# A change to a kernel

A Trainium2 kernel in raw Bass. Each change is traced through the code before it is run; then its result is given, and at the end why.

## The inputs

From the reference program:

~~~python
D_MODEL = 2048
BATCH = 1
SEQ = 256
DEPTH = 1
N_META = 16
CONV_W = D_MODEL // 2
N_CONV_GROUPS = 16
CONV_K = 3
RWKV_W = D_MODEL // 2
HEAD_N = 64
N_RWKV_HEADS = RWKV_W // HEAD_N
DECAY_LORA = 96
AAA_LORA = 96
GATE_LORA = 256
D_FF = 5632
FFN_K = 3
RMS_EPS = 1e-6
GN_EPS = 64e-5
DECAY_SCALE = math.exp(-0.5)
CONV_COLS = 3 * CONV_W
RWKV_COLS = 3 * RWKV_W + DECAY_LORA + AAA_LORA + GATE_LORA
IN_COLS = CONV_COLS + RWKV_COLS
N_MIXERS = 4
HEAD_DIM = 64
N_HEADS = D_MODEL // HEAD_DIM
N_KV_HEADS = N_HEADS // 4
GQA_GROUP = N_HEADS // N_KV_HEADS
WINDOW = 128
Q_BLOCK = 128
DIFF_HEADS = D_MODEL // (2 * HEAD_DIM)
DIFF_V_DIM = 2 * HEAD_DIM
HGRN_HEAD_DIM = 128
HGRN_HEADS = D_MODEL // HGRN_HEAD_DIM
HGRN_CHUNK = 64
IDX_HEADS = 16
IDX_DIM = 64
TOPK_MAX = 256
CONV_WIDTH = 3
NUM_BUCKETS = 32
MAX_DISTANCE = 128
N_SWA = len(range(0, DEPTH, N_MIXERS))
N_DIFF = len(range(1, DEPTH, N_MIXERS))
N_HGRN = len(range(2, DEPTH, N_MIXERS))
SWA_IN = sum(SWA_SPLITS)
def setup_inputs(seed=0):
    out = dict(first_inputs(seed))
    for name, value in second_inputs(seed + 1).items():
        if name != "x":
            out[name + "_2"] = value
    return out
def setup_inputs(seed=0):
    import zlib
    import numpy as np
    out = dict(_drawn_inputs(seed))
    spreads = {}
    factors = {'w_decay_up': 8.0, 'k_k': 7.489, 'ln_x_b': 3.223, 'swa_sinks_2': 5.346}
    for name, (base, spread) in spreads.items():
        noise = np.random.default_rng([zlib.crc32(name.encode()), seed]).standard_normal(out[name].shape)
        drawn = base * np.exp(spread * noise) if base else spread * noise
        out[name] = __import__('jax').numpy.asarray(drawn.astype(out[name].dtype))
    for name, factor in factors.items():
        out[name] = (out[name] * factor).astype(out[name].dtype)
    return out
~~~

## The kernel

This version passes the check below. Parts that the changes do not touch are left out, as marked.

~~~python
import math
from contextlib import ExitStack
import numpy as np
import concourse.bass as bass
from concourse import mybir
F32 = mybir.dt.float32
F32R = mybir.dt.float32r
ALU = mybir.AluOpType
ACT = mybir.ActivationFunctionType
P = 128
D = 2048
KT = D // P
SEQ = 256
N_META = 16
L = SEQ + N_META
D_FF = 5632
# ... lines 17 to 27 left out
LG = SEQ + 2
TG = L - LG
TU = L - SEQ
PROJECTIONS = [("w_in", 13, 8), ("w_out", 4, 8), ("gate_up", 22, 8), ("down", 4, 22),
               ("in2", 6, 8), ("out2", 4, 8), ("up2", 22, 8), ("down2", 4, 22)]
FIRST, GROUPS, CHUNKS = {}, {}, {}
_n = 0
for _name, _g, _c in PROJECTIONS:
    FIRST[_name], GROUPS[_name], CHUNKS[_name] = _n, _g, _c
# ... lines 37 to 49 left out
C = 64
# ... lines 51 to 94 left out
    def add(self):
        self.n = self.n + 1
        return self.n
    def enter(self, i, first, per_turn):
        self.start, self.per_turn = self.n, per_turn
# ... lines 100 to 102 left out
def program(nc, d):
    with ExitStack() as ctx:
# ... lines 105 to 118 left out
        wh = persistent("wh", [P, RING, 2, 512], F32R)
        wl = persistent("wl", [P, RING, 2, 512], F32R)
        vec = persistent("vec", [P, N_VEC])
        ident = persistent("ident", [P, P])
        ones = persistent("ones", [P, P])
        bones = persistent("bones", [P, P])
        rstd = persistent("rstd", [P, L])
        rstd_post = persistent("rstd_post", [P, L])
        LENT = base[0] - 4 * L
        sq = persistent("sq", [P, 2, L])
        sq_sum = persistent("sq_sum", [P, L])
        sq_last = persistent("sq_last", [P, 4, L])
# ... lines 131 to 134 left out
        sums = persistent("sums", [P, 2, 2])
        partial, spread = sums[:, 0], sums[:, 1]
        warmed = gn_eps
        R = base[0]
# ... lines 139 to 146 stand in the diff
        ych = region("ych", [P, RT, LG], 82816, F32R)
        ycl = region("ycl", [P, RT, LG], 91072, F32R)
        cum = region("cum", [P, RT, L], 99328)
        pe1 = region("pe1", [P, RT, C + 1], 108032)
# ... lines 151 to 196 left out
        gt = region("gt", [P, 4, LG], 52224)
        cv = region("cv", [P, 4, SEQ], 56352)
        sg = region("sg", [P, 4, SEQ], 60448)
        ut = region("ut", [P, 4, SEQ], 64544)
# ... lines 201 to 227 left out
        ps = ctx.enter_context(nc.psum_tensor("ps", [P, 8, 512], F32))
# ... lines 229 to 237 left out
        x_high, x_low, h_ready = sem("x_high"), sem("x_low"), sem("h_ready")
        sq_ready, sq_added = sem("sq_ready"), sem("sq_added")
        last_sq, gained, eps_ready = sem("last_sq"), sem("gained"), sem("eps_ready")
# ... lines 241 to 243 left out
        group_read = sem("group_read")
        cv_ready, sg_ready, av_ready, act_high, act_low = (sem("cv_ready"), sem("sg_ready"), sem("av_ready"),
                                                           sem("act_high"), sem("act_low"))
        dve_step, z_edge_zero = sem("dve_step"), sem("z_edge_zero")
# ... lines 248 to 274 left out
        ups_ready = sem("ups_ready")
# ... lines 276 to 281 left out
        G0, n = {}, 0
        for name, groups, _ in PROJECTIONS:
            G0[name] = n
# ... lines 285 to 288 left out
        def over(ap, tiles):
            return ap.unsqueeze(1).broadcast_to([ap.shape[0], tiles, ap.shape[1]])
        SUMS = [("w_in", L), ("w_out", LG), ("gate_up", LG), ("down", SEQ),
                ("in2", SEQ), ("out2", SEQ), ("up2", SEQ)]
        SUM = {name: s for s, (name, _) in enumerate(SUMS)}
        TOKENS = dict(SUMS)
# ... lines 295 to 301 stand in the diff
            if name in OUTPUTS:
                return [(0, 0, 0, n)]
            first = min(n, 512 - n)
            return [(0, n, 0, first)] + ([(1, n, first, n - first)] if first < n else [])
        def x_halves(name):
            if name == "up2":
                return x2[:, :, 0], x2[:, :, 1]
            if name == "gate_up":
                return xh[:, :, TG:L], xl[:, :, TG:L]
            return xh, xl
        def token_parts(name):
            parts = -(-TOKENS[name] // P)
            m = TOKENS[name] // parts
            return [(b, m * b, m) for b in range(parts)]
        root_column, inverse_column = root[:, 0:3], root[:, 4:7]
        XSPLIT = {"w_in": 0, "gate_up": 1, "in2": 2, "up2": 3}
        PAIRS = D_FF // 512
# ... lines 319 to 344 left out
        def _(sp):
# ... lines 346 to 352 left out
            for name, groups, chunks in PROJECTIONS:
                weights = d[name]
                first = FIRST[name]
                if first == 0:
# ... lines 357 to 368 left out
                    for n in range(RING, 4 * RING):
# ... lines 370 to 374 left out
                        for dst, src, sem_of in later[0:2]:
                            sp.dma_start(dst[:], d[src]).then_inc(sem_of, 16)
                        later = later[2:]
                        if n == 3 * RING - 1:
                            sp.dma_start(vec[:, KT:N_VEC], d["vec"][:, KT:N_VEC]).then_inc(vec_rest, 16)
# ... lines 380 to 389 left out
        def _(pool):
# ... lines 391 to 395 left out
            pool.memset(sq_last[:, 0, 0:P], 1.0).then_inc(spare_ready, 1)
            pool.wait_ge(eps_ready, 2)
            for s, (name, n) in enumerate(SUMS):
                q0 = SQ0[name]
                def add(k, slot):
                    pool.wait_ge(sq_ready, q0 + k + 1)
                    pool.wait_ge(sq_added, q0 + k)
                    pool.tensor_tensor(sq_sum[:, 0:n], sq_sum[:, 0:n], sq[:, slot, 0:n], ALU.add).then_inc(sq_added, 1)
# ... lines 404 to 414 stand in the diff
                    pool.wait_ge(nsinks_ready, 1)
                    for i in range(N_PAIRS):
                        first = 8 * (i // 4) + i % 4
                        if i >= 2:
# ... lines 419 to 421 left out
                if s:
                    continue
# ... lines 424 to 439 left out
        def _(act):
            def high(n, slot):
                if not isinstance(n, int):
                    act.wait_ge(landed[slot], (n - slot) * (16 // RING) + 16)
                    act.wait_ge(chunk_used, n - (RING - 1))
                else:
                    act.wait_ge(landed[slot], 16 * (n // RING + 1))
                    if n >= RING:
                        act.wait_ge(chunk_used, n - RING + 1)
                act.activation(wh[:, slot], raw[:, slot], ACT.Copy).then_inc(high_ready, 1)
            def highs(first, count, slot=0):
                if isinstance(first, int):
                    count = clamp(first, count)
                for c in range(count):
                    high(first + c, (slot + c) % RING)
            def clamp(first, count):
                return max(0, min(count, N_CHUNKS - first))
            def square(src, index, n):
                if index >= 2:
                    act.wait_ge(sq_added, index - 1)
                act.activation(sq[:, index % 2, 0:n], src, ACT.Square).then_inc(sq_ready, 1)
            def take_root(name):
                act.wait_ge(ss_done, SUM[name] + 1)
                if name in OUTPUTS:
# ... lines 464 to 468 left out
                    act.wait_ge(row_again, OUTPUTS.index(name) + 1)
# ... lines 470 to 474 left out
            def x_tile(name, k, t0, gain):
                n = TOKENS[name]
                act.activation(x_halves(name)[0][:, k, 0:n], h[:, k, t0:t0 + n], ACT.Copy, scale=vcol(gain, k)).then_inc(x_high, 1)
                if FIRST[name]:
                    square(h[:, k, t0:t0 + n], SQ0[name] + k, n)
            def opening(name, tile):
                first = FIRST[name]
                for c in range(8):
                    tile(2 * c)
                    if c == 0 and first == 0:
                        act.wait_ge(half_landed, 16)
                        act.activation(wh[:, 0, 0], raw[:, 0, 0], ACT.Copy).then_inc(half_high, 1)
# ... lines 487 to 491 left out
                    if c == 0:
                        act.wait_ge(landed[0], 16)
                        act.activation(wh[:, 0, 1], raw[:, 0, 1], ACT.Copy).then_inc(high_ready, 1)
# ... lines 495 to 497 left out
                    else:
                        highs(4 + c - 3, 1, (c - 3) % RING)
                if first:
                    highs(first + 16, 1)
                    take_root(name)
                    highs(first + 17, 2, 1)
                else:
                    for k in range(KT):
                        square(h[:, k], k, L)
                        if k in (3, 7, 11):
                            highs(9 + k // 4, 1, (9 + k // 4) % RING)
                    highs(12, 4)
                    take_root(name)
            def mix_group(name, g, src, n):
                if g == 3:
                    x = OUTPUTS.index(name)
                    for k in range(4):
                        if k < 3:
# ... lines 516 to 525 stand in the diff
                    act.wait_ge(chunk_used, FIRST[name] + (g + 1) * CHUNKS[name])
                    act.activation(second[:], ps[:, b:b + 4, SEQ:2 * SEQ], ACT.Copy).then_inc(second_ready, 1)
                act.wait_ge(group_read, G0[name] + g + 1)
                for k in range(4 * g, 4 * g + 4):
                    square(src[:, k, :], SQ0[name] + k, n)
                act.wait_ge(sq_ready, SQ0[name] + 4 * g + 4)
                for k in range(4 * g, 4 * g + 4):
                    act.activation(src[:, k, :], src[:, k, :], ACT.Copy, scale=vcol(POST_GAIN[name], k)).then_inc(gained, 1)
            def kept(name):
                return min(FIRST[name] + 4 * CHUNKS[name] + RING - 1, N_CHUNKS)
            def plain(name, evacuate, skipped=0, stops={}, ahead=0, late=0):
                first, per = FIRST[name], CHUNKS[name]
# ... lines 538 to 559 left out
            def more(first, count):
                slot = first % RING
# ... lines 562 to 565 left out
            act.dma_start(vec[:, 0:KT], d["vec"][:, 0:KT]).then_inc(vec_landed, 16)
# ... lines 567 to 603 left out
            act.activation(rkr[:], kn[:], ACT.Square).then_inc(pre_act, 1)
# ... lines 605 to 696 left out
            def residual_tile(name, k, t0, gain, base):
                act.wait_ge(h_ready, base + k + 1)
                x_tile(name, k, t0, gain)
            def feed_forward(name, block2):
# ... lines 701 to 710 left out
                def low_halves(p, half):
                    act.wait_ge(chunk_used, p * 16 + (first + 8 + 8 * half))
                    act.wait_ge(group_read, p * 2 + (G0[name] + half - 1))
                    act.wait_ge(rstd_ready, SUM[name] + 1)
                    act.activation(ups[half][:], ps[:, 4 * half:4 * half + 4, SEQ:2 * SEQ], ACT.Copy).then_inc(ups_ready, 1)
                def pair(p):
                    if block2:
                        highs(p * 16 + (first + 12), 1)
                        low_halves(p, 0)
                        highs(p * 16 + (first + 13), 2, 1)
                        gated(p)
                        highs(p * 16 + (first + 15), 6, 3)
                        low_halves(p, 1)
                        highs(p * 16 + (first + 21), 3, 1)
# ... lines 725 to 731 stand in the diff
                gated(0)
                highs(first + 20, 4)
                activated(0)
                highs(first + 24, 4)
                with act.Fori(1, PAIRS) as p:
# ... lines 737 to 741 left out
            opening("in2", lambda k: residual_tile("in2", k, TU, "norm0", 16))
            act.dma_start(sinks[:], d["sinks"]).then_inc(sinks_landed, 16)
            act.wait_ge(bias_stored, 16)
            act.wait_ge(x_high, 48)
            bias_src = bass.AP(scratch.tensor, 0, [[1, P], [384, N_HEADS], [1, SEQ]])
            act.dma_start(bias[:], bias_src).then_inc(bias_landed, 16)
            highs(FIRST["in2"] + 19, 6, 3)
# ... lines 749 to 790 left out
            opening("up2", lambda k: residual_tile("up2", k, TU, "norm2", 32))
            feed_forward("up2", True)
            act.wait_ge(chunk_used, FIRST["down2"])
# ... lines 794 to 797 left out
            def square_rows(g, t):
                if g + t:
                    act.wait_ge(squared, 2 * g + t)
                act.activation(spent[:], ps[:, 2 * g + t, :], ACT.Square, accum_out=squares[:, t, g:g + 1]).then_inc(squared, 1)
            def squares_of_rows(g):
                if g < 3:
                    act.wait_ge(chunk_used, FIRST["down2"] + (g + 1) * CHUNKS["down2"])
# ... lines 805 to 824 left out
        def _(dve):
            steps = Count()
            def half_split(kk):
                dve.tensor_tensor(wl[:, 0, kk], raw[:, 0, kk], wh[:, 0, kk].bitcast(F32), ALU.subtract).then_inc((half_low, low_ready)[kk], 1)
            def low(n, slot):
                dve.wait_ge(high_ready, n + 1)
                dve.tensor_tensor(wl[:, slot], raw[:, slot], wh[:, slot].bitcast(F32), ALU.subtract).then_inc(low_ready, 1)
            def lows(first, count, slot=0):
                for c in range(count):
                    low(first + c, (slot + c) % RING)
            def clamp(first, count):
                return max(0, min(count, N_CHUNKS - first))
            def more(first, count):
                slot = first % RING
# ... lines 839 to 841 left out
            def inverse_root(name, dst):
                s, n = SUM[name], TOKENS[name]
                dve.wait_ge(root_ready, s + 1)
                dve.reciprocal(dst[:, 0:n], root[:, 0:n]).then_inc(rstd_ready, 1)
                dve.wait_ge(rstd_ready, s + 1)
            def inverse_column_of(name):
                dve.wait_ge(root_ready, SUM[name] + 1)
                b, _, m = token_parts(name)[-1]
                dve.reciprocal(inverse_column[0:m, 0:b + 1], root_column[0:m, 0:b + 1]).then_inc(column_ready, 1)
                dve.wait_ge(row_done, OUTPUTS.index(name) + 1)
            def x_low_tile(name, k, t0, gain):
                n = TOKENS[name]
                dve.wait_ge(x_high, 16 * XSPLIT[name] + k + 1)
# ... lines 855 to 905 left out
            def group_full(name, g):
                ahead = {("w_out", 0): 4, ("in2", 0): 6}.get((name, g), 0)
                dve.wait_ge(chunk_used, FIRST[name] + (g + 1) * CHUNKS[name] + ahead)
# ... lines 909 to 920 left out
            def z_read(g):
# ... lines 922 to 925 left out
                if g == 6:
                    dve.tensor_tensor(z[:, 24:26, 1:L + 1], ps[:, 0:2, 0:L], over(rstd[:, 0:L], 2), ALU.mult).then_inc(front_read, 1)
                    dve.tensor_tensor(z[:, 26:28, 1:L + 1], ps[:, 2:4, 0:L], over(rstd[:, 0:L], 2), ALU.mult).then_inc(group_read, 1)
# ... lines 929 to 931 left out
            def z_shift(g):
# ... lines 933 to 935 left out
                dve.tensor_tensor(zd[:], z[:, 4 * g:4 * g + 4, 0:L], z[:, 4 * g:4 * g + 4, 1:L + 1],
                                  ALU.subtract).then_inc(dve_step, 1)
                dve.wait_ge(dve_step, steps.add())
# ... lines 939 to 947 left out
            def keys_by_rate():
# ... lines 949 to 953 left out
                last.then_inc(dve_step, 1)
                dve.wait_ge(dve_step, steps.add())
# ... lines 956 to 964 left out
            def inverse_lengths(c, half):
# ... lines 966 to 968 left out
                dve.tensor_scalar(part, part, 1e-12, None, ALU.max).then_inc(dve_step, 1)
                dve.wait_ge(dve_step, steps.add())
                dve.reciprocal(part, part).then_inc(dve_step, 1)
                steps.add()
            def unit_keys(c):
                n, t0 = CHUNK_LENGTHS[c], T0[c]
                dve.wait_ge(dve_step, steps.n)
                dve.scalar_tensor_tensor(kn[:, :, t0:t0 + n], kn[:, :, t0:t0 + n], -1.0, rkr[:, :, t0:t0 + n], ALU.mult,
                                         ALU.mult).then_inc(dve_step, 1)
                dve.wait_ge(dve_step, steps.add())
                dve.scalar_tensor_tensor(b_[:, :, t0:t0 + n], kn[:, :, t0:t0 + n], -1.0, b_[:, :, t0:t0 + n], ALU.mult,
                                         ALU.mult).then_inc(keys_ready, 1)
            def factors(c):
                n, t0 = CHUNK_LENGTHS[c], T0[c]
                dst = fac[c % 2]
# ... lines 984 to 1038 left out
            def conv_read(s):
# ... lines 1040 to 1044 left out
                if part == 2:
# ... lines 1046 to 1048 left out
                    dve.tensor_tensor(bg[:, 0:2], ps[:, 0:2, 2:LG + 2], over(rstd[:, TG:L], 2), ALU.mult).then_inc(front_read, 1)
                    dve.tensor_tensor(bg[:, 2:4], ps[:, 2:4, 2:LG + 2], over(rstd[:, TG:L], 2), ALU.mult).then_inc(group_read, 1)
                else:
                    if half:
                        dve.wait_ge(taps_done, half)
                    dst = hg if part else cg
                    dve.tensor_tensor(dst[:, 0:2], ps[:, 0:2, 0:LG + 2], over(rstd[:, TG - 2:L], 2), ALU.mult).then_inc(front_read, 1)
                    dve.tensor_tensor(dst[:, 2:4], ps[:, 2:4, 0:LG + 2], over(rstd[:, TG - 2:L], 2), ALU.mult).then_inc(group_read, 1)
# ... lines 1057 to 1061 left out
            def conv_rest(s):
                for age in range(4):
# ... lines 1064 to 1067 left out
                    if part == 1 and age == 0:
                        dve.wait_ge(group_read, g + 1)
                        dve.tensor_tensor(cg[:], cg[:], hg[:], ALU.mult).then_inc(dve_step, 1)
                        conv_step[0] = steps.add()
                    elif part == 1 and age == 1:
                        dve.wait_ge(dve_step, conv_step[0])
                        for j in range(4):
                            last = dve.tensor_scalar(cc[:, j], cg[:, j, 0:LG], vcol("conv_w", 4 * half + j), None, ALU.mult)
                        last.then_inc(dve_step, 1)
                        conv_step[0] = steps.add()
                    elif part == 1:
                        tap = age - 1
                        dve.wait_ge(dve_step, conv_step[0])
# ... lines 1081 to 1086 left out
                        else:
                            last.then_inc(dve_step, 1)
# ... lines 1089 to 1103 left out
            def level_matrix(c, l):
                if l == 2:
                    dve.wait_ge(tt_ready, level(c, 0))
                dve.tensor_tensor(am[l % 2][:], ga[:], over(lmask[:, l], RT), ALU.mult).then_inc(am_ready, 1)
            def bonus_keys(c):
# ... lines 1109 to 1111 left out
                dve.tensor_tensor(zr, zr, r_k, ALU.mult).then_inc(dve_step, 1)
                dve.wait_ge(dve_step, steps.add())
# ... lines 1114 to 1118 left out
            def inverse_spread(c, half):
                part = ysq[c][:, TILE_HALF[half], 0:CHUNK_LENGTHS[c]]
                dve.wait_ge(yroot_ready, c + 1)
                dve.reciprocal(part, part).then_inc(dve_step, 1)
                steps.add()
            def unit_y(c):
                n, t0 = CHUNK_LENGTHS[c], T0[c]
                dve.wait_ge(dve_step, steps.n)
                dve.tensor_tensor(kn[:, :, t0:t0 + n], kn[:, :, t0:t0 + n], ysq[c][:, :, 0:n], ALU.mult).then_inc(yn_ready, 1)
            def gated_bonus(t0, t1, landed_bonuses):
# ... lines 1129 to 1133 left out
                last.then_inc(dve_step, 1)
                steps.add()
            def gated(t0, t1, units):
                out = yg[:, :, t0 - TG:t1 - TG]
                dve.wait_ge(yn_ready, units)
                dve.tensor_tensor(out, kn[:, :, t0:t1], gatew[:, :, t0 - TG:t1 - TG], ALU.mult).then_inc(dve_step, 1)
                dve.wait_ge(dve_step, steps.add())
                dve.tensor_tensor(out, out, z[:, 20:28, 1 + t0:1 + t1], ALU.add).then_inc(yg_ready, 1)
            for c in range(N_RC):
# ... lines 1143 to 1148 left out
                dve.tensor_tensor(grk[:], grams(6)[:, :, 1], over(gmask[:, 1], RT), ALU.mult).then_inc(k_masked, 1)
                dve.wait_ge(gram_done, 2 * c + 2)
                dve.tensor_tensor(am[0][:], grams(4)[:, :, 0], over(lmask[:, 0], RT), ALU.mult).then_inc(am_ready, 1)
                dve.tensor_copy(ga[:], grams(4)[:, :, 0]).then_inc(dve_step, 1)
                ga_step = steps.add()
                dve.tensor_tensor(grb[:], grams(4)[:, :, 1], over(gmask[:, 1], RT), ALU.mult).then_inc(b_masked, 1)
                if c == 0:
                    z_shift(6)
                dve.wait_ge(dve_step, ga_step)
# ... lines 1158 to 1164 left out
                dve.tensor_tensor(tn[:], bank(7), over(identc[:], RT), ALU.add).then_inc(tn_ready, 1)
                dve.tensor_tensor(tt[:], bank(6), over(identc[:], RT), ALU.add).then_inc(tt_ready, 1)
# ... lines 1167 to 1218 left out
                if c < LAST:
                    dve.wait_ge(s_done, c + 1)
                    ends = pend[:, c].rearrange("p (b f) -> p b f", b=2).unsqueeze(3).broadcast_to([P, 2, 4, C])
                    if c:
                        dve.wait_ge(st_ready, c)
                        dve.tensor_tensor(by_half(st[:]), by_half(st[:]), halves(4), ALU.add).then_inc(dve_step, 1)
                        dve.wait_ge(dve_step, steps.add())
# ... lines 1226 to 1245 left out
            dve.tensor_tensor(yrl[:, :, TA - TG:LG], yg[:, :, TA - TG:LG], yrh[:, :, TA - TG:LG].bitcast(F32),
                              ALU.subtract).then_inc(y_low, 1)
            refill(s + 1)
            def mix_out(name, dst, n):
# ... lines 1250 to 1259 stand in the diff
                        return
                    group_full(name, g)
                    if name in WIDE:
                        dve.wait_ge(second_ready, 3 * WIDE.index(name) + g + 1)
                        dve.tensor_tensor(dst[:, 4 * g:4 * g + 4, :], banks(g, 0, n), second[:], ALU.add).then_inc(group_read, 1)
                        return
                    dve.tensor_copy(dst[:, 4 * g:4 * g + 4, :], banks(g, 0, n)).then_inc(group_read, 1)
# ... lines 1267 to 1269 left out
            dve.wait_ge(group_read, G0["gate_up"])
            dve.wait_ge(h_again, 16)
            def residual(src, n, t0, k, count, row=None):
                tiles, row = src[:, k:k + count, 0:n], over(rstd_post[:, 0:n] if row is None else row, count)
                dve.tensor_tensor(tiles, tiles, row, ALU.mult).then_inc(dve_step, 1)
                dve.wait_ge(dve_step, steps.add())
                dst = h[:, k:k + count, t0:t0 + n]
                dve.tensor_tensor(dst, dst, tiles, ALU.add).then_inc(h_ready, count)
            def residual_pairs(name, src, n, t0, gain):
                base = 16 * (XSPLIT[name] - 1)
                def pair(c):
                    if c == 0:
                        dve.wait_ge(gained, 3 * base // 4 + 12)
                        residual(src, n, t0, 0, 1, ps[:, 3, 0:n])
                        residual(src, n, t0, 1, 1, ps[:, 3, 0:n])
                        dve.wait_ge(rstd_ready, 2 * XSPLIT[name])
# ... lines 1286 to 1295 stand in the diff
                for j in range(4):
                    dve.tensor_scalar(dst[:, j], gt[:, j, 0:SEQ], vcol(taps, tile0 + j), None, ALU.mult).then_inc(dve_step, 1)
                    t[j] = steps.add()
                between(0)
                for tap in (1, 2):
                    if tap == 2:
                        between(1)
                    for j in range(4):
                        dve.wait_ge(dve_step, t[j])
                        ins = dve.scalar_tensor_tensor(dst[:, j], gt[:, j, tap:tap + SEQ],
                                                       vcol(taps, tile0 + (stride * tap + j)), dst[:, j],
                                                       ALU.mult, ALU.add)
                        if done is not None and tap == 2 and j == 3:
                            ins.then_inc(done, 1)
                        else:
                            ins.then_inc(dve_step, 1)
                            t[j] = steps.add()
            def feed_forward(name, block2):
# ... lines 1314 to 1325 stand in the diff
                    def between(x):
                        if opened and x:
                            lows(first + 18, 2, 2)
                            return
                        lows(p * 16 + (first + (17 if opened else 13) + x), 1, 1 + x)
                    dve.wait_ge(chunk_used, p * 16 + (first + (14 if opened else 8)))
                    if not (isinstance(p, int) and p + P0 == 0):
# ... lines 1333 to 1339 stand in the diff
                    convolve(cv, p * 4, "conv_ffn2" if block2 else "conv_ffn", 2 * FT if block2 else FT, between,
                             cv_ready)
                def upped(p):
                    def between(x):
                        lows(p * 16 + (first + 21 + x), 1, 1 + x)
                    dve.wait_ge(chunk_used, p * 16 + (first + 16))
                    if block2:
                        if isinstance(p, int) and p == 0:
                            dve.tensor_tensor(gt[:, :, 2:2 + SEQ], ps[:, 4:8, 0:SEQ], over(rstd[:, 0:SEQ], 4),
# ... lines 1349 to 1360 stand in the diff
                    dve.tensor_tensor(av[:], sg[:], ut[:], ALU.mult).then_inc(av_ready, 1)
                def split(p):
                    dve.wait_ge(av_ready, p + P0 + 1)
# ... lines 1364 to 1370 stand in the diff
                    lows(p * 16 + (first + 15), 6, 3)
                    upped(p)
                    lows(p * 16 + (first + 23), 1, 3)
                    split(p)
# ... lines 1375 to 1381 left out
                with dve.Fori(1, PAIRS) as p:
                    steps.enter(p, 1, per_turn)
                    pair(p)
                    steps.leave(PAIRS - 1)
# ... lines 1386 to 1389 left out
            dve.wait_ge(group_read, G0["in2"])
# ... lines 1391 to 1436 left out
            for i in range(N_PAIRS + 2):
# ... lines 1438 to 1441 left out
                if i < N_PAIRS:
# ... lines 1443 to 1445 left out
                    if i % 4 == 0:
                        dve.wait_ge(group_read, G0["in2"] + 3 + i // 4)
# ... lines 1448 to 1461 left out
            dve.wait_ge(group_read, G0["up2"])
# ... lines 1463 to 1469 left out
            def gained_rows(g):
                if g < 3:
# ... lines 1472 to 1476 left out
                    if g == 2:
                        dve.wait_ge(squared, 6)
                        dve.tensor_reduce(partial[:], squares[:, :, 0:3], mybir.AxisListType.X, ALU.add).then_inc(dve_step, 1)
                        dve.wait_ge(dve_step, steps.add())
# ... lines 1481 to 1495 left out
        def _(pe):
# ... lines 1497 to 1500 left out
            def last_group(name, moving, n):
                per = CHUNKS[name]
                n0 = FIRST[name] + 3 * per
                pe.wait_ge(group_read, G0[name] + 2)
                for c in range(per):
                    pe.wait_ge(low_ready, n0 + c + 1)
                    slot = (n0 + c) % RING
# ... lines 1508 to 1510 left out
                    for kk, m in order:
                        k = 2 * c + kk
                        hi, lo = moving(k)
                        out = ps[:, 4 + m, 0:n]
                        w_high, w_low = wh[:, slot, kk, m * P:(m + 1) * P], wl[:, slot, kk, m * P:(m + 1) * P]
                        pe.matmul(out, w_high, hi, start=(k == 0), stop=False)
                        pe.matmul(out, w_high, lo, start=False, stop=False)
                        last = pe.matmul(out, w_low, hi, start=False, stop=(k == 2 * per - 1))
# ... lines 1519 to 1521 left out
            def chunks_of(name, n0, slot0, parity, moving, n, rows, before=None, whole=True):
                per = CHUNKS[name]
                for c in rows:
                    if whole:
                        pe.wait_ge(low_ready, n0 + (c - rows[0] + 1))
# ... lines 1527 to 1540 stand in the diff
                            pe.matmul(out, w_high, hi, start=(k == 0), stop=False)
                            pe.matmul(out, w_high, lo, start=False, stop=False)
                            last = pe.matmul(out, w_low, hi, start=False, stop=(k == 2 * per - 1))
                    last.then_inc(chunk_used, 1)
            def spare(b, count):
                for _ in range(count):
                    pe.matmul(ps[:, b, 3 * P:4 * P], ones[:], ones[:], start=True, stop=True)
            def square_sum(name):
                output = name in OUTPUTS
                if output:
# ... lines 1551 to 1563 stand in the diff
                        last = pe.matmul(ps[:, b, col:col + n], ones[:], sq_sum[:, t:t + n], start=True, stop=True)
                last.then_inc(ss_done, 1)
                if output:
                    spare(3, 3)
                    pe.wait_ge(column_ready, OUTPUTS.index(name) + 1)
                    for row_bank, done in ((3, row_done), (2, row_again)):
                        for b, t, m in token_parts(name):
# ... lines 1571 to 1574 left out
            def whole(name, moving, halves, n, before):
                for parity in range(2):
                    pe.wait_ge(group_read, G0[name] + parity - 1)
                    group(name, parity, parity, moving, n, None if parity else before)
                pe.wait_ge(group_read, G0[name] + 1)
# ... lines 1580 to 1591 left out
            def tile_ready(name):
                return lambda k: pe.wait_ge(x_low, 16 * XSPLIT[name] + k + 1)
# ... lines 1594 to 1665 left out
            def fill(s):
                for x in FILL[s]:
# ... lines 1668 to 1681 left out
                    for m in range(4):
# ... lines 1683 to 1685 left out
                        w_high, w_low = wh[:, n % RING, kk, m * P:(m + 1) * P], wl[:, n % RING, kk, m * P:(m + 1) * P]
# ... lines 1687 to 1944 left out
            chunks_of("w_out", FIRST["w_out"] + 4, 0, 1, y_of, LG, range(0, 4))
            pe.wait_ge(y_low, 4)
            chunks_of("w_out", FIRST["w_out"] + 8, 0, 0, y_of, LG, range(4, 8))
            chunks_of("w_out", FIRST["w_out"] + 12, 0, 1, y_of, LG, range(4, 8))
            pe.wait_ge(group_read, G0["w_out"] + 1)
# ... lines 1950 to 1952 left out
            def feed_forward(name):
                n = TOKENS[name]
                r0 = G0[name]
                high, low = x_halves(name)
                def x_gate(k):
                    return high[:, k, 0:n], low[:, k, 0:n]
                def x_up(k):
                    return high[:, k, n - SEQ:n], low[:, k, n - SEQ:n]
# ... lines 1961 to 1967 stand in the diff
                    pe.wait_ge(group_read, 2 * p + r0)
                    group(name, 2 * p + 1, 1, second, SEQ)
            def down(name, p0):
                whole(name, lambda k: (act2[:, k], None), lambda k: (act2[:, k, 0], act2[:, k, 1]), SEQ,
# ... lines 1972 to 1975 left out
            def in2_piece(g, c0, c1):
                n0 = FIRST["in2"] + 8 * g + c0
                chunks_of("in2", n0, n0 % RING, 0, x_of(SEQ), SEQ, range(c0, c1))
            pe.wait_ge(group_read, G0["in2"] + 1)
            in2_piece(2, 0, 8)
            pe.wait_ge(group_read, G0["in2"] + 2)
# ... lines 1982 to 1985 left out
            def fill_attention(part):
                for x in part:
# ... lines 1988 to 1990 left out
                    if x < 48:
                        g, k = 3 + x // 16, x % 16
                        if k == 0:
                            pe.wait_ge(group_read, G0["in2"] + g)
                        hi, lo = xh[:, k, 0:SEQ], xl[:, k, 0:SEQ]
                    else:
                        k = x - 48
                        if k == 0:
                            pe.wait_ge(group_read, G0["out2"])
                        pe.wait_ge(o_low, k + 1)
                    for m in range(4):
                        w_high, w_low = wh[:, n % RING, kk, m * P:(m + 1) * P], wl[:, n % RING, kk, m * P:(m + 1) * P]
# ... lines 2003 to 2011 left out
            def scores(i):
# ... lines 2013 to 2015 left out
                if i % 4 == 1:
                    pe.wait_ge(group_read, G0["in2"] + 3 + g2)
# ... lines 2018 to 2063 left out
            pe.wait_ge(group_read, G0["out2"] + 1)
# ... lines 2065 to 2068 left out
            def turn_h(t):
                pe.wait_ge(group_read, G0["down2"])
                pe.wait_ge(h_ready, 48)
# ... lines 2072 to 2078 left out
            for g in range(4):
                if g < 2:
                    pe.wait_ge(group_read, G0["down2"] - 1)
# ... lines 2082 to 2087 left out
                for c, kk, t in order:
                    n = FIRST["down2"] + g * per + c
                    slot = n % RING
# ... lines 2091 to 2095 left out
                    if g == 0 and t == 0:
                        pe.wait_ge(act_low, PAIRS + k // 4 + 1)
# ... lines 2098 to 2119 left out
def _constants():
    i = np.arange(P)
    same_head = (i[:, None] // C == i[None, :] // C).astype(np.float32)
    src, dst = i[:, None] % C, i[None, :] % C
# ... lines 2124 to 2142 left out
def kernel(**inputs):
# ... lines 2144 to 2151 left out
    for half in range(2):
# ... lines 2153 to 2156 left out
    up2 = a["ffn_w_up_2"][0].reshape(D, 2, -1, 512).transpose(0, 2, 1, 3).reshape(D, -1)
# ... lines 2158 to 2188 left out
~~~

## The check

Each version is built for the chip and then run in the instruction-level simulator with its race detector on. The run must end, and the outputs must be finite and agree with the reference within bounds. A version can fail by a data race, a semaphore race, a deadlock, NaN or inf, wrong values, a read of memory that it has not written, or a refusal by the build. The simulator fills memory that was never written with NaN and refuses most reads of bytes that still belong to an earlier tile. The race detector takes semaphore waits and drains, with what follows from them, as order. Queue order serves between TensorE's matmuls and transposes, except in the row-tile case below; on another engine it does not order a compute instruction's write after an earlier compute instruction's read, whatever the distance. It also counts as data races, when nothing orders them, two engines on one PSUM bank and 32-partition quadrant, reads included; two matmuls from different row tiles of one tiling mode into one bank and quadrant; and two Pool instructions in which different Q7 cores both read or both write the same 16 partitions, the cores being counted from each operand's start partition. A wait on an engine's compute instruction covers its earlier compute instructions. Most reads of SBUF or PSUM bytes last written under another tensor's name are refused, padding included.

## Change 1, to the kernel above

~~~diff
--- before.py
+++ after.py
@@ -139,8 +139,8 @@
         def region(name, shape, offset, dt=F32):
             return at(name, shape, dt, R + offset)
         h = region("h", [P, KT, L], 0)
-        xh = region("xh", [P, KT, L], 17408, F32R)
-        xl = region("xl", [P, KT, L], 34816, F32R)
+        xx = region("xx", [P, 2, KT, L], 17408, F32R)
+        xh, xl = xx[:, 0], xx[:, 1]
         x2 = region("x2", [P, KT, 2, SEQ], 17408, F32R)
         second = region("second", [P, 4, SEQ], 34816)
         z = region("z", [P, 28, L + 1], 52224)
@@ -295,7 +295,7 @@
         OUTPUTS = ("w_out", "down", "out2")
         POST_GAIN = {"w_out": "g_post_mix", "down": "g_post_ffn", "out2": "norm1"}
         WIDE = ("down", "out2")
-        SQUARES = {name: KT - 2 if name in OUTPUTS else KT for name in SUM}
+        SQUARES = {name: KT - 3 if name in OUTPUTS else KT for name in SUM}
         SQ0 = {name: sum(SQUARES[x] for x, _ in SUMS[:s]) for name, s in SUM.items()}
         def sum_parts(name):
             n = TOKENS[name]
@@ -404,11 +404,14 @@
                 pool.wait_ge(sq_ready, q0 + 1)
                 if s:
                     pool.wait_ge(ss_done, s)
-                pool.tensor_copy(sq_sum[:, 0:n], sq[:, 0, 0:n]).then_inc(sq_added, 1)
-                add(1, 1)
+                even, odd = q0 % 2, 1 - q0 % 2
+                pool.tensor_copy(sq_sum[:, 0:n], sq[:, even, 0:n]).then_inc(sq_added, 1)
+                add(1, odd)
                 with pool.Fori(1, SQUARES[name] // 2) as i:
-                    add(2 * i, 0)
-                    add(2 * i + 1, 1)
+                    add(2 * i, even)
+                    add(2 * i + 1, odd)
+                if SQUARES[name] % 2:
+                    add(SQUARES[name] - 1, even)
                 if name == "in2":
                     pool.wait_ge(sinks_landed, 16)
                     pool.tensor_scalar(nsinks[:], sinks[:], -1.0, None, ALU.mult).then_inc(nsinks_ready, 1)
@@ -516,10 +519,10 @@
                             act.wait_ge(tile_done, 3 * x + k + 1)
                         else:
                             act.wait_ge(chunk_used, FIRST[name] + 4 * CHUNKS[name])
-                        if k < 2:
-                            square(ps[:, 4 + k, 0:n], SQ0[name] + KT - 4 + k, n)
+                        if k == 0:
+                            square(ps[:, 4, 0:n], SQ0[name] + KT - 4, n)
                         else:
-                            act.activation(sq_last[:, k - 2, 0:n], ps[:, 4 + k, 0:n], ACT.Square).then_inc(last_sq, 1)
+                            act.activation(sq_last[:, k - 1, 0:n], ps[:, 4 + k, 0:n], ACT.Square).then_inc(last_sq, 1)
                     return
                 if name in WIDE:
                     b = 4 * (g % 2)
@@ -725,7 +728,9 @@
                     else:
                         highs(p * 16 + (first + 12), 3)
                         gated(p)
-                        highs(p * 16 + (first + 15), 9, 3)
+                        highs(p * 16 + (first + 15), 6, 3)
+                        low_halves(p, 1)
+                        highs(p * 16 + (first + 21), 3, 1)
                     activated(p)
                     highs(p * 16 + (first + 24), 4)
                 highs(first + 19, 1, 3)
@@ -1250,10 +1255,10 @@
                 def evacuate(g):
                     if g == 3:
                         for k in range(4):
-                            if k < 2:
-                                dve.wait_ge(sq_ready, SQ0[name] + KT - 4 + k + 1)
+                            if k == 0:
+                                dve.wait_ge(sq_ready, SQ0[name] + KT - 3)
                             else:
-                                dve.wait_ge(last_sq, 2 * OUTPUTS.index(name) + k - 1)
+                                dve.wait_ge(last_sq, 3 * OUTPUTS.index(name) + k)
                             last = dve.tensor_scalar(dst[:, 4 * g + k, :], ps[:, 4 + k, 0:n], vcol(POST_GAIN[name], 4 * g + k),
                                                      None, ALU.mult)
                         last.then_inc(group_read, 1)
@@ -1286,10 +1291,10 @@
                     for k in (2 * c, 2 * c + 1):
                         dve.wait_ge(h_ready, base + k + 1)
                         x_low_tile(name, k, t0, gain)
+                    if c == 1:
+                        lows(FIRST[name] + 3, 1, 3)
                     if c < 7:
                         residual(src, n, t0, 2 * c + 2, 2)
-                    if c == 0:
-                        lows(FIRST[name] + 3, 1, 3)
                 return pair
             def convolve(dst, tile0, taps, stride, between, done=None):
                 t = [0] * 4
@@ -1314,12 +1319,11 @@
                 first = FIRST[name]
                 P0 = PAIRS if block2 else 0
                 n = TOKENS[name]
-                def joined(p, half):
-                    dst = gt[:, :, 2:2 + SEQ]
-                    dve.wait_ge(ups_ready, p * 2 + (half - 1))
+                def joined(p, half, dst):
+                    dve.wait_ge(ups_ready, p * 2 + (PAIRS + half - 2) if block2 else p)
                     dve.tensor_tensor(dst, ps[:, 4 * half:4 * half + 4, 0:SEQ], ups[half][:], ALU.add).then_inc(group_read, 1)
                     dve.wait_ge(group_read, p * 2 + (G0[name] + 1 + half))
-                    dve.tensor_tensor(dst, dst, over(rstd[:, 0:SEQ], 4), ALU.mult).then_inc(dve_step, 1)
+                    dve.tensor_tensor(dst, dst, over(rstd[:, n - SEQ:n], 4), ALU.mult).then_inc(dve_step, 1)
                     dve.wait_ge(dve_step, steps.add())
                 def gated(p):
                     opened = isinstance(p, int) and p == 0
@@ -1333,7 +1337,7 @@
                         dve.wait_ge(sg_ready, p + P0)
                     off = 2 if block2 else 0
                     if block2 and not opened:
-                        joined(p, 0)
+                        joined(p, 0, gt[:, :, 2:2 + SEQ])
                     else:
                         dve.tensor_tensor(gt[:, :, off:off + n], ps[:, 0:4, 0:n], over(rstd[:, 0:n], 4), ALU.mult).then_inc(group_read, 1)
                         dve.wait_ge(group_read, p * 2 + (G0[name] + 1))
@@ -1349,12 +1353,15 @@
                                               ALU.mult).then_inc(group_read, 1)
                             dve.wait_ge(group_read, p * 2 + (G0[name] + 2))
                         else:
-                            joined(p, 1)
+                            joined(p, 1, gt[:, :, 2:2 + SEQ])
                         convolve(ut, p * 4 + FT, "conv_ffn2", 2 * FT, between)
                         dve.wait_ge(dve_step, steps.n)
                     else:
-                        dve.tensor_tensor(ut[:], ps[:, 4:8, 0:SEQ], over(rstd[:, 2:2 + SEQ], 4), ALU.mult).then_inc(group_read, 1)
-                        dve.wait_ge(group_read, p * 2 + (G0[name] + 2))
+                        if isinstance(p, int) and p == 0:
+                            dve.tensor_tensor(ut[:], ps[:, 4:8, 0:SEQ], over(rstd[:, 2:2 + SEQ], 4), ALU.mult).then_inc(group_read, 1)
+                            dve.wait_ge(group_read, p * 2 + (G0[name] + 2))
+                        else:
+                            joined(p, 1, ut[:])
                         between(0)
                         between(1)
                     dve.wait_ge(sg_ready, p + P0 + 1)
@@ -1364,7 +1371,7 @@
                     dve.wait_ge(act_high, p + P0 + 1)
                     dve.tensor_tensor(actl[:, bass.ds(p * 4, 4), :], av[:], acth[:, bass.ds(p * 4, 4), :].bitcast(F32),
                                       ALU.subtract).then_inc(act_low, 1)
-                per_turn = 25 if block2 else 11
+                per_turn = 25 if block2 else 12
                 def pair(p):
                     lows(p * 16 + (first + 12), 1)
                     gated(p)
@@ -1527,14 +1534,25 @@
                     slot = (slot0 + c - rows[0]) % RING
                     for kk in range(2):
                         k = 2 * c + kk
+                        hi, lo = moving(k)
+                        if before and lo is not None and FIRST[name] and k == 0:
+                            pe.wait_ge(x_high, 16 * XSPLIT[name] + 1)
+                            for w in (wh, wl):
+                                for m in range(4):
+                                    pe.matmul(ps[:, 4 * parity + m, 0:n], w[:, slot, 0, m * P:(m + 1) * P], hi, start=(w is wh),
+                                              stop=False)
+                            before(0)
+                            for m in range(4):
+                                last = pe.matmul(ps[:, 4 * parity + m, 0:n], wh[:, slot, 0, m * P:(m + 1) * P], lo, start=False,
+                                                 stop=False)
+                            continue
                         if before:
                             before(k)
-                        hi, lo = moving(k)
                         for m in range(4):
                             out = ps[:, 4 * parity + m, 0:n]
                             w_high, w_low = wh[:, slot, kk, m * P:(m + 1) * P], wl[:, slot, kk, m * P:(m + 1) * P]
                             if lo is None:
-                                pe.matmul(ps[:, 4 * parity + m, :], w_high, hi.rearrange("p s n -> p (s n)"),
+                                pe.matmul(ps[:, 4 * parity + m, :].rearrange("p (s n) -> p s n", s=2), w_high, hi,
                                           start=(k == 0), stop=False)
                                 last = pe.matmul(out, w_low, hi[:, 0], start=False, stop=(k == 2 * per - 1))
                                 continue
@@ -1551,13 +1569,14 @@
                     pe.wait_ge(group_read, G0[name] + 3)
                 if output:
                     x = OUTPUTS.index(name)
-                    for k in range(2):
-                        pe.wait_ge(last_sq, 2 * x + k + 1)
+                    for k in range(3):
+                        pe.wait_ge(last_sq, 3 * x + k + 1)
                         for b, t, m in token_parts(name):
-                            pe.matmul(ps[0:m, b, 0:1], sq_last[:, k, t:t + m], ones[:, 0:1], start=(k == 0), stop=False)
-                    pe.wait_ge(sq_added, SQ0[name] + SQUARES[name])
-                    for b, t, m in token_parts(name):
-                        last = pe.matmul(ps[0:m, b, 0:1], sq_sum[:, t:t + m], ones[:, 0:1], start=False, stop=True)
+                            last = pe.matmul(ps[0:m, b, 0:1], sq_last[:, k, t:t + m], ones[:, 0:1], start=(k == 0), stop=(k == 2))
+                        if k == 1:
+                            pe.wait_ge(sq_added, SQ0[name] + SQUARES[name])
+                            for b, t, m in token_parts(name):
+                                pe.matmul(ps[0:m, b, 0:1], sq_sum[:, t:t + m], ones[:, 0:1], start=False, stop=False)
                 else:
                     pe.wait_ge(sq_added, SQ0[name] + SQUARES[name])
                     for b, col, t, n in sum_parts(name):
@@ -1961,7 +1980,9 @@
                 def x_both(k):
                     return x2[:, k], None
                 open_two(name, (x_gate, x_up), (n, SEQ))
-                first, second = (x_both, x_both) if name == "up2" else (x_gate, x_up)
+                def x_up_both(k):
+                    return xx[:, :, k, TU:L], None
+                first, second = (x_both, x_both) if name == "up2" else (x_gate, x_up_both)
                 with pe.Fori(1, PAIRS) as p:
                     pe.wait_ge(group_read, 2 * p + (r0 - 1))
                     group(name, 2 * p, 0, first, n)
~~~

### Trace

1. The hunks in order.
 - Regions: `xh` and `xl` become views of one tensor `xx` [P,2,KT,L] at 17408.
 - `SQUARES`: 13 instead of 14 for `w_out`, `down`, `out2`; `SQ0` shifts.
 - Pool: slots of `sq` follow the parity of `q0`, with an odd tail.
 - `mix_group`: one square goes to `sq`, three to `sq_last` (`last_sq` +3).
 - ACT `pair`: gate_up gains `low_halves(p, 1)` (`ups[1]`, `ups_ready`).
 - `mix_out`: new waits on `sq_ready` and `last_sq`.
 - `residual_pairs`: `lows(FIRST+3)` moves from c=0 to c=1.
 - `joined`: takes `dst`, with new `ups_ready` counts and rstd columns; `upped` uses it; `per_turn` is 12.
 - `chunks_of`: tile k=0 starts on `x_high`, before `before(0)`.
 - `square_sum`: three `sq_last` matmuls with `sq_sum` between them.
 - PE `feed_forward`: `x_up_both` on banks 4-7.

2. Layout. The size of `xx` per partition is 2·16·272·4 = 34816 bytes, ending at 52224 where `z` begins, as before. Its second half starts at 17408+17408 = 34816, the old `xl`. ACT and DVE write `xh`/`xl` through `x_halves`, so the bytes carry the name `xx` when `xx[:, :, k, TU:L]` reads them. Columns: `x_gate` views start at TG = 272−258 = 14, and `x_up` takes `n - SEQ:n`, columns 16 to 272, which is TU:L. Both agree.

3. Pool parity. `SQ0`: w_in 0, w_out 16, gate_up 29, down 45, in2 58, out2 74, up2 87. ACT writes slot `index % 2`. For gate_up q0=29, so even=1: tile 0 has index 29, slot 1; tile 1 has index 30, slot 0. For w_out, Fori(1,6) adds k=2..11 and the tail adds k=12, index 28, slot 0 = even. Thirteen increments result. The ACT reuse wait `sq_added >= index - 1` matches these counts.

4. Last group. ACT k=0 has index SQ0+12, so `sq_ready` becomes SQ0+13; DVE waits `SQ0[name] + KT - 3` = SQ0+13. For k=1..3 ACT writes `sq_last` slots 0..2, within the four allocated, and DVE waits 3x+1, 3x+2, 3x+3. Each DVE read of bank 4+k therefore follows the ACT read. In `square_sum`, k=0 starts banks 0..parts−1, k=1 adds, `sq_sum` adds after `sq_added`, k=2 stops; `last` is the final k=2 matmul, so `ss_done` comes last. Any alias of `sq_last` slot 2 would sit in lines which are left out.

5. Does the new ACT copy in gate_up meet its consumers? At p=1 ACT waits `chunk_used` first+32 (group 3 complete) and `group_read` 2+G0. DVE waits `ups_ready >= 1`. At p=5 the values are 5 on both sides; at p=10, 10. Then up2 p=1 half 0 waits 2+11+0−2 = 11, the eleventh increment; half 1 waits 12. Overwriting `ups[1]` at p+1 waits `group_read` 2p+2+G0, exactly the joined read of turn p. The PE rewrites banks 4-7 only after `group_read` 2p+r0, so both readers are done. Where `ups[1]` lies is left out.

6. Steps per gate_up turn: `convolve` gives 4 + 4 + 3 = 11, with the last one on `cv_ready`; `joined` adds one, giving 12. The rstd slice `n - SEQ:n` is 2:258 for gate_up and 0:256 for up2. ACT order highs 15..20, copy, highs 21..23 faces DVE lows 15..20, `upped`, lows 21, 22, then 23. Chunk 20 waits for chunk 16 to be used, and that needs only the gate read by `gated(p)`, already earlier on DVE. No cycle appears.

7. The two-half matmul: moving [P,2,256] is 512 columns, out is `ps[:, 4+m, :]` seen as [P,2,256], one bank. The high halves start at k=0 and `w_low` adds into columns 0:256. Legal, and it matches `joined`, which sums both halves.

8. Moved `lows`: at c=1 the DVE needs `x_high` for tiles 2 and 3, whose residuals were issued at c=0. The old place also came after those residuals, so no later residual is newly required. The ACT line that makes that high half is left out.

9. Early tile 0 in `chunks_of`. Values: the four `wh` matmuls start banks 4·parity+m, four `wl` add, then `before(0)` and four with `lo`. The product set is complete; `w[:, slot]` is covered by `low_ready`; `last` is set again at kk=1. Sums are right.

10. Which order did `before(0)` carry besides x_low? `tile_ready` waits `x_low` 16·XSPLIT+1. On DVE, `pair(0)` runs `residual(src, n, t0, 0, 1, ps[:, 3, 0:n])`, then `residual(src, n, t0, 1, 1, ps[:, 3, 0:n])`, then waits `rstd_ready`, then `x_low_tile` 0. So the old wait covered both DVE reads of PSUM bank 3.

11. The new wait is `x_high >= 16*XSPLIT + 1`. For gate_up that is 17, reached by ACT `x_tile` 0, which waits only `h_ready` base+1 = 1. That increment is on the add of residual 0. Residual 1 comes after it on DVE, and its first instruction reads bank 3 with no wait on PE. Meanwhile the PE issues m=0..3 with start=True; with parity 0, m=3 writes `ps[:, 3, 0:258]`.

12. Is there another edge? `low_ready` for the opening chunk: `lows(FIRST+3)` inside `pair` shows that chunks 0..2 are split elsewhere, and no `lows` stands between residual 1 and `x_low_tile` 0. `group_read` and `column_ready` are raised before the residuals. ACT's row read of bank 2 precedes `x_tile` on ACT, so `x_high` covers that one. Nothing printed waits for `h_ready` base+2 ahead of the matmul. The body of `open_two` is left out; only a wait there, or an opening on banks 4-7, would change this.

13. The overlap is also real in time: residual 1's multiply starts directly behind the add that releases ACT, while ACT and then PE need about one activation each. The Trainium skill's PSUM page says that a TensorE write and a VectorE read of one bank and quadrant collide; here matmul data may also replace the row that residual 1 multiplies by. in2 and up2 repeat the pattern with bases 16 and 32.

14. Weighing: counts, slots, shapes and the joined halves close. The unclosed access is the PE write of bank 3 after `x_high`, unordered with DVE's second read of `ps[:, 3, 0:n]`. It would be met first at the opening of gate_up, as a data race; wrong values would be only its consequence. The forecast is a data race, with the unseen body of `open_two` as the main doubt.

Verdict before the run: it fails with a data race (chance of passing: 18 in 100).

### Result

The version failed with a data race.

~~~text
PsumBankConflict: PSUM bank conflict (core 0): PE WRITE(ps) and the earlier DVE READ(ps) both use PSUM bank 3, partitions 0-31, and nothing orders them: the earlier instruction is DVE instruction #485 and engine PE is only synchronized with DVE instructions through #484.
Prior Instruction I-4044 : DVE TensorTensor out=[dt.float32@mix_set+258:[[4128, 128], [1, 258]]] in=[dt.float32@mix_set+258:[[4128, 128], [1, 258]], dt.float32@ps_set+1536:[[4096, 128], [1, 258]]] op=AluOpType.mult  update:S[dve_step]++1
Current Instruction I-11924 :  PE Matmult out=[dt.float32@ps_set+1536:[[4096, 128], [1, 258]]] in=[dt.float32r@xx_set+14:[[8704, 128], [1, 258]], dt.float32r@wh_set+384:[[4096, 128], [1, 128]]] start_tensor_calc=True stop_tensor_calc=False tile_size=(128, 128) tile_position=(0, 0) 
~~~

## Trying a fix

Steps 10 and 11 found it. DVE #485 is residual 1's multiply reading `ps[:, 3, 0:n]`; PE reaches only #484, residual 0's add, through `x_high`. PE needs `h_ready` base+2, that is `16 * XSPLIT[name] - 14`, before its start matmuls. No other printed place has the slip.

~~~diff
--- before.py
+++ after.py
@@ -1538,4 +1538,5 @@
                         if before and lo is not None and FIRST[name] and k == 0:
                             pe.wait_ge(x_high, 16 * XSPLIT[name] + 1)
+                            pe.wait_ge(h_ready, 16 * XSPLIT[name] - 14)
                             for w in (wh, wl):
                                 for m in range(4):
~~~

The second `h_ready` count sits on residual 1's add, behind both reads of bank 3, so PE now follows them. The values are 2, 18 and 34. DVE itself waits for that count before the next residual, so later increments stay ordered, and the residual needs nothing from the waiting PE. The tile still starts before `x_low`. The doubt is a second fault hidden behind the first, in unseen lines of `open_two` or the placement of `ups[1]`. Chance of passing: 80 in 100.

The patched version passed the check.

The run confirms that the second `h_ready` count orders both bank 3 reads before the matmuls in the simulator; the patched version was not run on a chip. It cures the fault, but the wait stands ahead of m=0, while only m=3 writes bank 3 at parity 0. It rules out any overlap of m=0..2 with residual 1. By the printed code, a wait just before the first matmul of m=3 would still allow that and order the same reads. No hunk was tested alone.

## Why change 1 failed

A TensorE write and a VectorE read of one PSUM bank and quadrant must be ordered; the rule comes from the check and the PSUM page. Before the change, `before(k)` ahead of every tile's matmuls supplied that order. On a chip an overlap raises `PSUM_COLLISION`. Whether the two would overlap there was not measured.

The trace in hindsight. Steps 10 to 12 decided it. Step 13 claims more than the pages support in "The overlap is also real in time": by the ScalarE and VectorE formulas the multiply lasts about 409/0.96 = 426 ns and the 258-column activation with a pointer scale about 495 ns, with three matmuls before m=3. The VectorE formula was measured on SBUF inputs, while one input here lies in PSUM. So only the missing order is shown. The result settles the doubt about the left-out `open_two`: no wait there ordered bank 3, and the opening did write that bank. The in2 and up2 repeats of step 13 are covered in the patched version by 18 and 34. Steps 4 and 5 left the places of `sq_last` and `ups` open; the patched version showed no fault there.

To carry over. When an early start swaps one wait for a weaker one, list every access the old wait also ordered, including another engine's reads of the PSUM bank that the moved matmul overwrites, and find the increment that still covers each.
